# A change to a kernel

A Trainium2 kernel in Tile. Each change is traced through the code before it is run; then its result is given, and at the end why.

## The inputs

From the reference program:

~~~python
D_MODEL = 1024
BATCH = 1
SEQ = 256
DEPTH = 2
CHUNK = 64
Q_BLOCK = 128
EPS = 1e-5
CONV_K = 4
D_MIX = D_MODEL
D_FF = 2816
DA_HEADS = 4
DA_QK = D_MODEL // 32
DA_V = 2 * DA_QK
DA_ROT = DA_QK // 4
ROPE_THETA = 500000.0
M_HEADS = 8
M_HEADDIM = 64
M_INNER = M_HEADS * M_HEADDIM
M_GROUPS = 2
M_STATE = 128
G_HEADS = 4
G_DK = 64
G_DV = 64
ALPHA = (2.0 * DEPTH) ** 0.25
BETA_INIT = (8.0 * DEPTH) ** -0.25
IN_SIZES = (DA_HEADS * 2 * DA_QK, DA_HEADS * 2 * DA_QK, DA_HEADS * DA_V,
            M_INNER, M_INNER + 2 * M_GROUPS * M_STATE, M_HEADS,
            G_HEADS * G_DK, G_HEADS * G_DK, G_HEADS * G_DV, G_HEADS * G_DV, G_HEADS, G_HEADS)
D_IN = sum(IN_SIZES)
IN_SPLITS = tuple(int(s) for s in np.cumsum(IN_SIZES)[:-1])
kernel_name = 'chunk_causal_hybrid_head_groups'
_drawn_inputs = setup_inputs
def setup_inputs(seed: int = 0) -> dict:
    key = jax.random.key(seed)
    ks = iter(jax.random.split(key, 40))
    f32 = jnp.float32
    L = DEPTH
    def nrm(shape, scale):
        return jax.random.normal(next(ks), shape, f32) * scale
    def gain(shape):
        return 1.0 + nrm(shape, 0.02)
    def dt_bias_init(shape):
        u = jax.random.uniform(next(ks), shape, f32, minval=math.log(1e-3), maxval=math.log(1e-1))
        dt = jnp.exp(u)
        return dt + jnp.log(-jnp.expm1(-dt))
    def a_log_init(shape):
        return jnp.log(jax.random.uniform(next(ks), shape, f32, minval=1.0, maxval=16.0))
    return {
        'x': jax.random.normal(next(ks), (BATCH, SEQ, D_MODEL), f32),
        'ffn1_w_gu': nrm((L, D_MODEL, 2 * D_FF), D_MODEL ** -0.5),
        'ffn1_w_down': nrm((L, D_FF, D_MODEL), D_FF ** -0.5 * BETA_INIT),
        'ln1_g': gain((L, D_MODEL)),
        'ln1_b': nrm((L, D_MODEL), 0.02),
        'w_in': nrm((L, D_MODEL, D_IN), D_MODEL ** -0.5),
        'da_lambda': nrm((L, 4, DA_QK), 0.1),
        'da_subln_w': gain((L, DA_V)),
        'm_conv_w': nrm((L, CONV_K, M_INNER + 2 * M_GROUPS * M_STATE), CONV_K ** -0.5),
        'm_conv_b': nrm((L, M_INNER + 2 * M_GROUPS * M_STATE), 0.02),
        'm_dt_bias': dt_bias_init((L, M_HEADS)),
        'm_A_log': a_log_init((L, M_HEADS)),
        'm_D': gain((L, M_HEADS)),
        'm_norm_w': gain((L, M_INNER)),
        'g_conv_w': nrm((L, CONV_K, 2 * G_HEADS * G_DK + G_HEADS * G_DV), CONV_K ** -0.5),
        'g_A_log': a_log_init((L, G_HEADS)),
        'g_dt_bias': dt_bias_init((L, G_HEADS)),
        'g_norm_w': gain((L, G_DV)),
        'w_out': nrm((L, D_MIX, D_MODEL), D_MIX ** -0.5 * BETA_INIT),
        'ln2_g': gain((L, D_MODEL)),
        'ln2_b': nrm((L, D_MODEL), 0.02),
        'ffn2_w_gu': nrm((L, D_MODEL, 2 * D_FF), D_MODEL ** -0.5),
        'ffn2_w_down': nrm((L, D_FF, D_MODEL), D_FF ** -0.5 * BETA_INIT),
        'ln3_g': gain((L, D_MODEL)),
        'ln3_b': nrm((L, D_MODEL), 0.02),
    }
def setup_inputs(seed=0):
    import zlib
    import numpy as np
    out = dict(_drawn_inputs(seed))
    spreads = {}
    factors = {'da_lambda': 5.69,
     'da_subln_w': 8.0,
     'm_conv_b': 5.442,
     'm_D': 8.0,
     'm_norm_w': 7.591,
     'g_A_log': 4.391,
     'g_norm_w': 8.0}
    for name, (base, spread) in spreads.items():
        noise = np.random.default_rng([zlib.crc32(name.encode()), seed]).standard_normal(out[name].shape)
        drawn = base * np.exp(spread * noise) if base else spread * noise
        out[name] = __import__('jax').numpy.asarray(drawn.astype(out[name].dtype))
    for name, factor in factors.items():
        out[name] = (out[name] * factor).astype(out[name].dtype)
    return out
~~~

## The kernel

This version passes the check below. Parts that the changes do not touch are left out, as marked.

~~~python
import math
from contextlib import ExitStack
import numpy as np
import concourse.bass as bass
import concourse.tile as tile
from concourse import mybir
from concourse._compat import with_exitstack
F32 = mybir.dt.float32
F32R = mybir.dt.float32r
AF = mybir.ActivationFunctionType
ALU = mybir.AluOpType
AX = mybir.AxisListType
PE = mybir.EngineType.PE
P = 128
SEQ = 256
D = 1024
DFF = 2816
L = 2
KD = D // P
NCH = DFF // 256
EPS = 1e-5
ALPHA = (2.0 * L) ** 0.25
CONV_K = 4
SP = 2
NBIG, NHALF, NH, NS = 15, 7, 7, 36
LAG = 5
TSC = 2
SLOW = 0.9
PACE = {}
WORD = (0, 1, 6, 7, 2, 3, 4, 5)
NW = LAG + 2
NRAW = 5
C_ID, C_UT, C_SL, C_M1, C_LV = 0, 128, 256, 384, 512
LEVELS = (2, 4, 8, 16, 32)
C_COS = C_LV + 64 * len(LEVELS)
C_SEL = C_COS + 2 * 16
C_N = C_SEL + 2
WIN = (
    ("dqk", ((0, 512),), None),
    ("gd", ((512, 256), (3336, 8), (2304, 8)), None),
    ("qk0", ((2568, 128), (2312, 128)), (0, 128)),
    ("qk1", ((2696, 128), (2440, 128)), (0, 128)),
    ("v", ((2824, 256),), (0, 128)),
    ("m00", ((1280, 256),), (0, 128)),
    ("m01", ((1536, 256),), (0, 128)),
    ("m10", ((1792, 256),), (0, 128)),
    ("m11", ((2048, 256),), (0, 128)),
    ("mz", ((768, 512),), None),
    ("gz", ((3080, 256),), None),
)
def lambda_init(layer):
    return 0.8 - 0.6 * math.exp(-0.3 * layer)
def constants():
    c = np.zeros((P, C_N), np.float32)
    i = np.arange(P)
    c[:, C_ID : C_ID + P] = np.eye(P)
    c[:, C_UT : C_UT + P] = i[:, None] <= i[None, :]
    c[:, C_SL : C_SL + P] = i[:, None] > i[None, :]
    c[:, C_M1 : C_M1 + P] = -1.0 * ((i[:, None] + 1 == i[None, :]) & (i[:, None] % 2 == 0))
    for n, s in enumerate(LEVELS):
        cols = i[(i // s) % 2 == 0]
        rows = ((i // s) % 2 == 1)[:, None] & (i[:, None] // (2 * s) == cols[None, :] // (2 * s))
        c[:, C_LV + 64 * n : C_LV + 64 * (n + 1)] = rows
    freq = np.float32(500000.0) ** (-np.arange(0, 8, 2, dtype=np.float32) / np.float32(8))
    ang = np.arange(SEQ, dtype=np.float32)[:, None] * freq[None, :]
    cos, sin = np.cos(ang), np.sin(ang)
    for b in range(2):
        r = slice(b * P, (b + 1) * P)
        at = C_COS + 16 * b
        c[:, at : at + 16] = np.concatenate([cos[r], cos[r], -sin[r], sin[r]], 1)
    c[:, C_SEL : C_SEL + 2] = i[:, None] // 64 == np.arange(2)[None, :]
    return c
class Kernel:
    def __init__(self, ctx, tc, a, out):
        self.tc, self.nc, self.a, self.out = tc, tc.nc, a, out
        pool = lambda name, bufs, **kw: ctx.enter_context(tc.tile_pool(name=name, bufs=bufs, **kw))
        self.const = pool("const", 1)
        self.raw_p = pool("raw", NRAW)
        self.wh_p = pool("wh", NW)
        self.wl_p = pool("wl", NW)
        self.xt_p = pool("xt", 4)
        self.big_p = pool("big", NBIG)
        self.w_p = pool("w", NHALF)
        self.h_p = pool("h", NH)
        self.s_p = pool("s", NS)
        self.gb_p = pool("gb", 1)
        psum = dict(space=bass.MemoryType.PSUM)
        self.ps_p = pool("ps", 4, **psum)
        self.aux_p = pool("aux", 4, **psum)
        self.n = 0
    def name(self, s):
        self.n += 1
        return f"{s}_{self.n}"
    def big(self, shape, name, dt=F32):
        assert int(np.prod(shape)) <= 1024
        return self.big_p.tile([P, *shape], dt, tag="big", name=self.name(name))
    def w(self, shape, name, dt=F32):
        assert int(np.prod(shape)) <= 512
        return self.w_p.tile([P, *shape], dt, tag="w", name=self.name(name))
    def h(self, b, shape, name, dt=F32):
        assert int(np.prod(shape)) <= 256
        return self.h_p.tile([P, *shape], dt, tag="h", name=self.name(name))
    def s(self, b, n, name):
        assert n <= 48
        t = self.s_p.tile([P, 48], F32, tag="s", name=self.name(name))
        return t[:, :n]
    def aux(self, b, name):
        return self.aux_p.tile([P, 512], F32, tag="aux", name=self.name(name))
    def ps(self, name):
        return self.ps_p.tile([P, 512], F32, tag="ps", name=self.name(name))
    def setup(self):
        nc, a = self.nc, self.a
        c = self.const
        self.x = [c.tile([P, D], F32, name=f"x{b}") for b in range(2)]
        cst = c.tile([P, C_N], F32, name="cst")
        nc.sync.dma_start(cst[:, 0:P], a["cst"][:, 0:P])
        self.load_x(0)
        self.cst = cst
        self.ident = cst[:, C_ID : C_ID + P]
        self.UT = cst[:, C_UT : C_UT + P]
        self.SL = cst[:, C_SL : C_SL + P]
        self.M1 = cst[:, C_M1 : C_M1 + P]
        self.sel = cst[:, C_SEL : C_SEL + 2]
        self.neghalf = c.tile([P, 16], F32, name="neghalf")
        nc.gpsimd.memset(self.neghalf, -0.5)
    def load_x(self, b):
        for n in range(2):
            s = slice(n * 512, (n + 1) * 512)
            self.nc.sync.dma_start(self.x[b][:, s], self.a["x"][0, b * P : (b + 1) * P, s])
    def setup_late(self):
        nc, a = self.nc, self.a
        c = self.const
        nc.sync.dma_start(self.cst[:, P:], a["cst"][:, P:])
        yield 2
        def bc(name, n, *aps):
            t = c.tile([P, n], F32, name=name)
            at = 0
            for ap in aps:
                nc.sync.dma_start(t[:, at : at + ap.shape[0]], ap.partition_broadcast(P))
                at += ap.shape[0]
            return t
        self.bias12, self.nA, self.mD, self.mnw, self.gnw, self.subw, self.nlam = ([] for _ in range(7))
        rows = c.tile([P, P], F32, name="convrows")
        for l in range(L):
            r0 = 64 * l
            nc.sync.dma_start(rows[r0 : r0 + 32], a["m_conv_w"][l].rearrange("k (t c) -> (k t) c", c=P))
            nc.sync.dma_start(rows[r0 + 32 : r0 + 40], a["m_conv_b"][l].rearrange("(t c) -> t c", c=P))
            nc.sync.dma_start(rows[r0 + 40 : r0 + 64], a["g_conv_w"][l].rearrange("k (t c) -> (k t) c", c=P))
            yield 2
            self.bias12.append(bc(f"bias12_{l}", 12, a["g_dt_bias"][l], a["m_dt_bias"][l]))
# ... lines 151 to 160 left out
        ps = self.aux(0, "cwps")
        nc.tensor.transpose(ps[:, :P], rows, self.ident)
        self.cw = c.tile([P, P], F32, name="cw")
        nc.vector.tensor_copy(self.cw, ps[:, :P])
        for l in range(L):
# ... lines 166 to 169 left out
            for m in range(2):
                q = self.h(0, [32], "lq")
                nc.vector.tensor_mul(q, lp[:, l, 2 * m, :], lp[:, l, 2 * m + 1, :])
                nc.vector.tensor_reduce(pr[:, m : m + 1], q, axis=AX.X, op=ALU.add)
            e = self.s(0, 2, "lexp")
            nc.scalar.activation(e, pr, AF.Exp)
            lam = c.tile([P, 1], F32, name=f"lam_{l}")
            nc.vector.tensor_sub(lam, e[:, 0:1], e[:, 1:2])
            nc.vector.tensor_scalar(lam, lam, lambda_init(l), None, op0=ALU.add)
            self.nlam.append(lam)
    def mm3(self, ps, xh, xl, ws, start, stop):
        mm = self.nc.tensor.matmul
        for p, (wh, wl) in zip(ps, ws):
            mm(p, lhsT=xh, rhs=wh, start=start, stop=False)
            mm(p, lhsT=xh, rhs=wl, start=False, stop=False)
            if stop:
                mm(p, lhsT=xl, rhs=wh, start=False, stop=True)
            self.clock += 3 * wh.free_size() / 2400
        if not stop:
            for p, (wh, wl) in zip(ps, ws):
                mm(p, lhsT=xl, rhs=wh, start=False, stop=False)
    def split_from(self, src, hi, lo):
        self.nc.scalar.copy(hi, src)
        self.nc.vector.tensor_tensor(lo, src, hi.bitcast(F32), op=ALU.subtract)
    def transposes(self, srcs, ps):
        for n, t in enumerate(srcs):
            self.nc.tensor.transpose(ps[:, n * P : (n + 1) * P], t, self.ident)
            self.clock += 0.107
    def load(self, u):
        nc = self.nc
        raw = self.raw_p.tile([P, 1024], F32, tag="raw", name=self.name("raw"))
        if u["kind"] in ("gu", "win"):
# ... lines 202 to 204 left out
            k0 = u["part"] * ks * P
            for c0, n in u["cols"]:
                nc.sync.dma_start(
                    t[:, :, at : at + n], u["w"][k0 : k0 + ks * P, c0 : c0 + n].rearrange("(k p) n -> p k n", p=P)
                )
                at += n
            u["n"] = ks * width
        else:
            nc.sync.dma_start(raw, u["w"][u["k"] * P : (u["k"] + 1) * P, :])
            u["n"] = 1024
        u["raw"] = raw
    def split(self, u):
        raw, n = u["raw"], u["n"]
        wh = self.wh_p.tile([P, 1024], F32R, tag="wh", name=self.name("wh"))
        wl = self.wl_p.tile([P, 1024], F32R, tag="wl", name=self.name("wl"))
        for i in range(SP):
            h = slice(i * n // SP, (i + 1) * n // SP)
            self.split_from(raw[:, h], wh[:, h], wl[:, h])
        u["wh"], u["wl"] = wh, wl
    def ready(self, u, b):
        if u["kind"] in ("gu", "win"):
            n = u["part"] * u["ks"] // 4
            return all((u["seg"], n, i) in self.xready for i in ((0, 1) if u["both"] else (b,)))
        return (u["k"] // 2, b) in (self.hT if u["kind"] == "down" else self.mT)
    def job(self, u, b):
        wh, wl = u["wh"], u["wl"]
        if u["kind"] in ("gu", "win"):
            width, ks = u["width"], u["ks"]
            g = u["group"]
            if u["part"] == 0:
                g["ps", b] = [self.ps("ps") for _ in range(len(u["tiles"]) // 2 if u["both"] else 1)]
            banks = g["ps", b]
            last = u["part"] == KD // ks - 1
            if u["both"]:
                for i, c0 in enumerate(u["tiles"]):
                    o = banks[i // 2][:, 256 * (i % 2) : 256 * (i % 2) + 256]
                    for kk in range(ks):
                        k = u["part"] * ks + kk
                        xh, xl = (t[:, :, k % 4, :] for t in self.xT[k // 4])
                        s = slice(kk * width + c0, kk * width + c0 + P)
                        end = last and kk == ks - 1
                        for n, (a, x) in enumerate(((wh[:, s], xh), (wh[:, s], xl), (wl[:, s], xh))):
# ... lines 247 to 250 left out
                        self.clock += 3 * 256 / 2400
                    if i < len(u["tiles"]) - 1:
                        self.step()
                if last:
                    self.spawn(u["then"](u, *banks))
                return
            ps = banks[0][:, :width]
            for kk in range(ks):
                k = u["part"] * ks + kk
                xh, xl = (t[:, b, k % 4, :] for t in self.xT[k // 4])
                s = slice(kk * width, (kk + 1) * width)
                self.mm3([ps], xh, xl, [(wh[:, s], wl[:, s])], k == 0, k == KD - 1)
            if last:
                self.spawn(u["then"](u, b, ps))
        else:
            if u["first"]:
                self.po[b] = [self.ps("po") for _ in range(2)]
            parts = self.hT if u["kind"] == "down" else self.mT
            t, kk = parts[u["k"] // 2, b], u["k"] % 2
            ws = [(wh[:, n * 512 : (n + 1) * 512], wl[:, n * 512 : (n + 1) * 512]) for n in range(2)]
# ... lines 271 to 276 left out
    def spawn(self, chain):
        self.chains.append([self.clock, chain, 0])
        self.go(self.chains[-1])
        self.chains = [c for c in self.chains if c[0] is not None]
    def go(self, c):
        rest = next(c[1], None)
        pace = PACE.get(c[1].__name__, (SLOW,))
        c[0] = None if rest is None else self.clock + pace[min(c[2], len(pace) - 1)] * rest
        c[2] += 1
    def step(self):
        for c in list(self.chains):
            if c[0] is not None and c[0] <= self.clock:
                self.go(c)
        self.chains = [c for c in self.chains if c[0] is not None]
    def mm(self, out, lhsT, rhs, start=True, stop=True):
        self.nc.tensor.matmul(out, lhsT=lhsT, rhs=rhs, start=start, stop=stop)
        self.clock += max(0.213, rhs.free_size() * 4 / 2400)
    def load_gb(self, g, bb):
        nc = self.nc
        tg = self.gb_p.tile([P, D], F32, tag="g", name=self.name("g"))
        tb = self.gb_p.tile([P, D], F32, tag="b", name=self.name("b"))
        nc.sync.dma_start(tg, g.partition_broadcast(P))
        nc.sync.dma_start(tb, bb.partition_broadcast(P))
        self.gb = (tg, tb)
    def norm(self, b, po, scale, seg, last):
# ... lines 302 to 319 left out
        if not last:
            yield 5.5
            yield from self.make_xT(b, seg + 1)
    def rsqrt(self, b, ap, mul, add, n):
        nc = self.nc
        t = self.s(b, n, "rs")
        nc.gpsimd.tensor_scalar(t, ap, mul, add, op0=ALU.mult, op1=ALU.add)
        r = self.s(b, n, "rsq")
        nc.gpsimd.tensor_tensor(r, t, self.neghalf[:, :n], op=ALU.pow)
        return r
    def make_xT(self, b, seg):
# ... lines 331 to 333 left out
        for n in range(2):
            ps = self.aux(b, "xps")
            self.transposes([x[:, (4 * n + k) * P : (4 * n + k + 1) * P] for k in range(4)], ps)
            if b == 0:
                self.next_xT.append(
                    [self.xt_p.tile([P, 2, 4, P], F32R, tag="xt", name=self.name(s)) for s in ("xh", "xl")]
# ... lines 340 to 345 left out
    def to_parts(self, t, b, src, name):
        ps = self.aux(b, name + "ps")
        self.transposes([src[:, k * P : (k + 1) * P] for k in range(2)], ps)
        self.split_from(ps[:, : 2 * P].rearrange("p (k t) -> p k t", k=2), t[:, b, 0], t[:, b, 1])
    def both_parts(self, srcs, name):
        ps = self.aux(0, name + "ps")
        self.transposes([src[:, k * P : (k + 1) * P] for src in srcs for k in range(2)], ps)
        t = self.big([2, 2, 2, P], name, F32R)
        ps = ps.rearrange("p (b k t) -> p b k t", b=2, k=2)
        self.split_from(ps, t[:, :, 0], t[:, :, 1])
        return t
# ... lines 357 to 369 left out
    def after_gu2(self, u, *banks):
        nc = self.nc
        tmp = self.big([2, 2, 256], "sghh")
        sg, hh = tmp[:, 0], tmp[:, 1]
        for j, ps in enumerate(banks):
            nc.scalar.activation(sg[:, j], ps[:, 0:256], AF.Silu)
            nc.vector.tensor_mul(hh[:, j], ps[:, 256:512], sg[:, j])
        t = self.big([2, 2, 2, P], "hT", F32R)
        self.split_from(hh.rearrange("p j (b t) -> p b j t", b=2), t[:, :, 0], t[:, :, 1])
        yield 1.0
        for b in range(2):
            self.hT[u["c"], b] = t[:, b]
    def after_win(self, u, *rest):
        return getattr(self, "after_" + u["name"])(u["l"], *rest)
    def until(self, *keys):
        while any(k not in self.mx for k in keys):
            yield 0.3
    def conv(self, l, ps, acc, tiles, kind, name):
        nc = self.nc
        c0 = 64 * l + (0 if kind == "m" else 40)
        nt = 8 if kind == "m" else 6
        x = ps.rearrange("p (i t) -> p i t", i=2)
        col = lambda k, t: self.cw[:, c0 + k * nt + t : c0 + k * nt + t + 1]
        before = self.w([2, 256], name + "tap")
        for i, t in enumerate(tiles):
            if kind == "m":
                bias = self.cw[:, c0 + 32 + t : c0 + 33 + t]
                nc.scalar.activation(acc[:, i], x[:, i], AF.Identity, scale=col(3, t), bias=bias)
            else:
                nc.scalar.activation(acc[:, i], x[:, i], AF.Copy, scale=col(3, t))
            nc.scalar.activation(before[:, i, 1:], x[:, i, 0:255], AF.Copy, scale=col(2, t))
        a = acc[:, :, 1:]
        nc.vector.tensor_add(a, a, before[:, :, 1:])
        for i, t in enumerate(tiles):
            for k in (1, 0):
                d = 3 - k
                nc.vector.scalar_tensor_tensor(
                    acc[:, i, d:], in0=x[:, i, 0 : 256 - d], scalar=col(k, t), in1=acc[:, i, d:],
                    op0=ALU.mult, op1=ALU.add,
                )
        nc.scalar.activation(acc, acc, AF.Silu)
    def after_gd(self, l, b, ps):
        nc = self.nc
        if b == 0:
            self.dv = self.w([2, 256], "dv")
            self.gates = self.s(b, 32, "gates")
        nc.scalar.copy(self.gates[:, 16 * b : 16 * b + 16], ps[:, 256:272])
        nc.scalar.copy(self.dv[:, b], ps[:, 0:256])
        if b == 1:
            self.spawn(self.decays(l, self.gates.rearrange("p (b n) -> p b n", b=2)))
        yield 0.5
        self.mx["dv", b] = True
    def decays(self, l, hv):
        nc = self.nc
        ve = nc.vector
        stt = ve.scalar_tensor_tensor
        two = lambda t: t.rearrange("p (b n) -> p b n", b=2)
        be = self.s(0, 8, "be")
        nc.scalar.activation(two(be), hv[:, :, 0:4], AF.Exp, scale=-1.0)
        u = self.s(0, 24, "u")
        ve.tensor_tensor(two(u), hv[:, :, 4:16], self.bias12[l].unsqueeze(1).to_broadcast([P, 2, 12]), op=ALU.add)
        e = self.s(0, 24, "e")
        nc.scalar.activation(e, u, AF.Abs)
        nc.scalar.activation(e, e, AF.Exp, scale=-1.0)
        ve.tensor_scalar(be, be, 1.0, None, op0=ALU.add)
        beta = self.s(0, 8, "beta")
        ve.reciprocal(beta, be)
        yield 0.5
        d = self.s(0, 24, "d")
        ve.tensor_scalar(d, e, 2.0, None, op0=ALU.add)
        ve.reciprocal(d, d)
        z = self.s(0, 24, "z")
# ... lines 442 to 446 left out
        for k in (15.0, 13.0, 11.0, 9.0, 7.0, 5.0, 3.0):
            stt(q, in0=q, scalar=1.0 / k, in1=z2, op0=ALU.add, op1=ALU.mult)
        stt(q, in0=q, scalar=1.0, in1=z, op0=ALU.add, op1=ALU.mult)
        ve.tensor_scalar(u, u, 0.0, None, op0=ALU.max)
        sp = self.s(0, 24, "sp")
        stt(sp, in0=q, scalar=2.0, in1=u, op0=ALU.mult, op1=ALU.add)
        a12 = self.s(0, 24, "a12")
        ve.tensor_tensor(two(a12), two(sp), self.nA[l].unsqueeze(1).to_broadcast([P, 2, 12]), op=ALU.mult)
        yield 4
        ps = self.aux(0, "csps")
        self.mm(ps[:, 0:24], lhsT=self.UT, rhs=a12)
        self.mm(ps[:, 24:48], lhsT=self.SL, rhs=a12)
        ecs = self.s(0, 48, "ecs")
        nc.scalar.activation(ecs, ps[:, 0:48], AF.Exp)
        self.mx.update(beta=beta, dt=two(sp)[:, :, 4:12], ecs=two(ecs[:, 0:24]), erev=two(ecs[:, 24:48]))
        for n in range(3):
            ex = self.big([2, 4, P], "ex")
            for b in range(2):
                r = self.w([4, P], "ar")
                at = 12 * b + 4 * n
                ve.tensor_tensor(
                    r,
                    a12[:, at : at + 4].unsqueeze(2).to_broadcast([P, 4, P]),
                    self.UT.unsqueeze(1).to_broadcast([P, 4, P]),
                    op=ALU.mult,
                )
                yield 0.7
                pd = self.aux(b, "dps")
                self.mm(pd, lhsT=self.SL, rhs=r.rearrange("p h l -> p (h l)"))
                nc.scalar.activation(ex[:, b].rearrange("p h l -> p (h l)"), pd, AF.Exp)
            yield 0.6
            if n == 0:
                e8 = ex.rearrange("p b h l -> p (b h) l")
                ve.tensor_tensor(e8, e8, self.UT.unsqueeze(1).to_broadcast([P, 8, P]), op=ALU.mult)
            self.mx["E", n] = ex
    def after_v(self, l, ps):
        nc = self.nc
        vT = self.w([2, 256], "vT")
        self.conv(l, ps, vT, (4, 5), "g", "gv")
        yield 4
        pv = self.aux(0, "vtok")
        self.transposes([vT[:, k, b * P : (b + 1) * P] for b in range(2) for k in range(2)], pv)
        v = self.w([8, 64], "gv")
        nc.scalar.copy(v.rearrange("p h d -> p (h d)"), pv)
        yield 0.5
        self.mx["gv"] = v
    def after_qk0(self, l, ps):
        self.qk, self.sq = self.big([4, 256], "qk"), self.big([4, 256], "sq")
        self.conv(l, ps, self.qk[:, 0:2], (2, 0), "g", "gqk")
        self.nc.scalar.activation(self.sq[:, 0:2], self.qk[:, 0:2], AF.Square)
        yield 0
    def after_qk1(self, l, ps):
        self.conv(l, ps, self.qk[:, 2:4], (3, 1), "g", "gqk")
        self.nc.scalar.activation(self.sq[:, 2:4], self.qk[:, 2:4], AF.Square)
        yield 5
        self.spawn(self.delta(l, self.qk, self.sq))
    def delta(self, l, qk, sq):
        nc = self.nc
        ve = nc.vector
        yield from self.until("beta")
        beta = self.mx["beta"]
        blk = lambda b: slice(b * P, (b + 1) * P)
        pss = self.aux(0, "ssps")
        for b in range(2):
            for i in range(4):
                at = 8 * b + 2 * i
                self.mm(pss[:, at : at + 2], lhsT=sq[:, i, blk(b)], rhs=self.sel)
        ss = self.s(0, 16, "ss")
        ve.tensor_scalar(ss, pss[:, 0:16], 1e-6, None, op0=ALU.add)
        r8 = self.s(0, 16, "r8")
        nc.gpsimd.tensor_tensor(r8, ss, self.neghalf, op=ALU.pow)
        yield from self.until(("E", 0))
        ecs, erev, E = self.mx["ecs"], self.mx["erev"], self.mx["E", 0]
        pick = lambda t, a: t.rearrange("p (c a i) -> p c a i", c=4, a=2)[:, :, a, :]
        pair = lambda t: t.rearrange("p (c i) -> p c i", c=4)
        d, nk, rq = self.s(0, 8, "d"), self.s(0, 8, "nk"), self.s(0, 8, "rq")
        ve.tensor_tensor(pair(d), pick(r8, 0), pick(r8, 0), op=ALU.mult)
        ve.tensor_mul(d, d, beta)
        ve.tensor_tensor(pair(nk), pick(r8, 0), pick(ss, 0), op=ALU.mult)
        ve.tensor_scalar(pair(rq), pick(r8, 1), 0.125, None, op0=ALU.mult)
        LA = []
        for b in range(2):
            t = self.big([2, 2, 2, P], "LA")
            pl = [self.aux(b, "laps") for _ in range(2)]
            for j in range(2):
                for p in range(2):
                    o = slice(64 * p, 64 * p + 64)
                    self.mm(
                        pl[p][:, 256 * j : 256 * j + 256],
                        lhsT=qk[o, 2 * j, blk(b)],
                        rhs=qk[o, 2 * j : 2 * j + 2, blk(b)],
                    )
            for p in range(2):
                for j in range(2):
                    hd = 2 * j + p
                    ve.scalar_tensor_tensor(
                        t[:, p, j],
                        in0=pl[p][:, 256 * j : 256 * j + 256].rearrange("p (a t) -> p a t", a=2),
                        scalar=d[:, 4 * b + hd : 4 * b + hd + 1],
                        in1=E[:, b, hd : hd + 1, :].to_broadcast([P, 2, P]),
                        op0=ALU.mult,
                        op1=ALU.mult,
                    )
            LA.append(t)
            yield 0.5
        b4 = lambda t: t.unsqueeze(2).to_broadcast([P, 4, 64])
        x4 = self.h(0, [4, 64], "x4")
        de = self.s(0, 4, "de")
        ve.tensor_mul(de, d[:, 0:4], erev[:, 0, 0:4])
        pk = self.aux(0, "ktok")
        self.transposes([qk[:, 0, 0:P], qk[:, 2, 0:P]], pk)
        ve.tensor_tensor(x4, pk[:, 0:256].rearrange("p (h d) -> p h d", h=4), b4(de), op=ALU.mult)
        TT = yield from self.inverse(LA)
        yield from self.until("gv")
        rhs = self.w([8, 64], "rhs")
        ve.tensor_tensor(rhs, self.mx["gv"], nk.unsqueeze(2).to_broadcast([P, 8, 64]), op=ALU.mult)
        ne = self.s(0, 4, "ne")
        ve.tensor_scalar(ne, ecs[:, 1, 0:4], -1.0, None, op0=ALU.mult)
        go = self.w([8, 64], "go")
        oS = self.h(1, [4, 64], "oS")
        S = self.h(0, [2, 64], "S")
        for b in range(2):
            if b == 1:
                pr = [self.aux(b, "rps") for _ in range(2)]
                for a in range(2):
                    for j in range(2):
                        for p in range(2):
                            o = slice(64 * p, 64 * p + 64)
                            at = 128 * a + 64 * j
                            self.mm(pr[p][:, at : at + 64], lhsT=qk[o, 2 * j + a, blk(1)], rhs=S[o, j, :])
                for p in range(2):
                    for j in range(2):
                        hd = 2 * j + p
                        ve.scalar_tensor_tensor(
                            rhs[:, 4 + hd],
                            in0=pr[p][:, 64 * j : 64 * j + 64],
                            scalar=ne[:, hd : hd + 1],
                            in1=rhs[:, 4 + hd],
                            op0=ALU.mult,
                            op1=ALU.add,
                        )
                for p in range(2):
                    ve.tensor_tensor(
                        oS[:, p::2, :],
                        pr[p][:, 128:256].rearrange("p (j d) -> p j d", j=2),
                        ecs[:, 1, p:4:2].unsqueeze(2).to_broadcast([P, 2, 64]),
                        op=ALU.mult,
                    )
                yield 1.8
            vnew = self.h(b, [4, 64], "vnew")
            pn = self.aux(b, "vnps")
            for hd in range(4):
                self.mm(pn[:, 64 * hd : 64 * hd + 64], lhsT=TT[:, 4 * b + hd, :], rhs=rhs[:, 4 * b + hd, :])
            nc.scalar.copy(vnew.rearrange("p h d -> p (h d)"), pn[:, 0:256])
            yield 0.8
            if b == 0:
                pS = self.aux(b, "sps")
                for hd in range(4):
                    o = slice(64 * (hd % 2), 64 * (hd % 2) + 64)
                    j = hd // 2
                    self.mm(pS[o, 64 * j : 64 * j + 64], lhsT=x4[:, hd, :], rhs=vnew[:, hd, :])
                nc.scalar.copy(S.rearrange("p j d -> p (j d)"), pS[:, 0:P])
            po = self.aux(b, "ops")
            for hd in range(4):
                self.mm(po[:, 64 * hd : 64 * hd + 64], lhsT=LA[b][:, hd % 2, hd // 2, 1, :], rhs=vnew[:, hd, :])
            out = go[:, 4 * b : 4 * b + 4]
            if b == 0:
                nc.scalar.copy(out.rearrange("p h d -> p (h d)"), po[:, 0:256])
                yield 0.5
            else:
                ve.tensor_tensor(out, po[:, 0:256].rearrange("p (h d) -> p h d", h=4), oS, op=ALU.add)
        sq2 = self.w([8, 64], "sq2")
        nc.scalar.activation(sq2, go, AF.Square)
        gs = self.s(0, 8, "gss")
        ve.tensor_reduce(gs, sq2, axis=AX.X, op=ALU.add)
        ve.tensor_mul(gs, gs, rq)
        ve.tensor_mul(gs, gs, rq)
        r = self.rsqrt(0, gs, 1.0 / 64, EPS, 8)
        ve.tensor_mul(r, r, rq)
        yield 3.5
        ve.tensor_tensor(go, go, r.unsqueeze(2).to_broadcast([P, 8, 64]), op=ALU.mult)
        yield from self.until("gw")
        ve.tensor_mul(go, go, self.mx["gw"])
        yield 0.6
        t = self.both_parts([go[:, 4 * b : 4 * b + 4].rearrange("p h d -> p (h d)") for b in range(2)], "mT")
        yield 0.8
        for b in range(2):
            self.mT[3, b] = t[:, b]
    def inverse(self, LA):
        nc = self.nc
        ve = nc.vector
        TT = self.big([8, P], "TT")
        T = self.big([8, P], "T")
        flat = lambda t: t.rearrange("p h t -> p (h t)")
        LT = lambda e: LA[e // 4][:, e % 2, e % 4 // 2, 0, :]
        for b in range(2):
            ve.tensor_tensor(
                TT[:, 4 * b : 4 * b + 4, :].rearrange("p (j q) t -> p q j t", q=2),
                LA[b][:, :, :, 0, :],
                self.M1.unsqueeze(1).unsqueeze(1).to_broadcast([P, 2, 2, P]),
                op=ALU.mult,
            )
        ve.tensor_tensor(TT, TT, self.ident.unsqueeze(1).to_broadcast([P, 8, P]), op=ALU.add)
        lo, hi = slice(0, 64), slice(64, P)
        for n, s in enumerate(LEVELS):
            cols = lambda t, half: t.rearrange("p h (c x s) -> p h c x s", x=2, s=s)[:, :, :, half, :]
            col1 = lambda t, half: t.rearrange("p (c x s) -> p c x s", x=2, s=s)[:, :, half, :]
            view = lambda t: t.rearrange("p (h c s) -> p h c s", h=8, s=s)
            mask = self.cst[:, C_LV + 64 * n : C_LV + 64 * n + 64]
            G = self.big([8, P], "G")
            ve.memset(cols(G, 1), 0.0)
            ve.transpose(out=flat(T), in_=flat(TT))
            yield 4 if n == 0 else 2.3
            pg = self.aux(0, "gps")
            for e in range(8):
                self.mm(pg[:, 64 * e : 64 * e + 64], lhsT=LT(e), rhs=col1(T[:, e, :], 0))
            ve.tensor_tensor(
                cols(G, 0),
                view(pg),
                mask.rearrange("p (c s) -> p c s", s=s).unsqueeze(1).to_broadcast([P, 8, 64 // s, s]),
                op=ALU.mult,
            )
            yield 1.2
            if s == 32:
                pd = self.aux(0, "ups")
                for e in range(8):
                    self.mm(pd[lo, 32 * e : 32 * e + 32], lhsT=TT[lo, e, lo], rhs=G[lo, e, 0:32])
            pu = self.aux(0, "ups")
            for e in range(8):
                self.mm(pu[:, 64 * e : 64 * e + 64], lhsT=G[:, e, :], rhs=col1(TT[:, e, :], 1))
            if s == 32:
                dT = pd[lo, 0:256].rearrange("p (h s) -> p h s", h=8)
                ve.tensor_tensor(T[lo, :, 0:32], T[lo, :, 0:32], dT, op=ALU.subtract)
            ve.tensor_tensor(cols(TT, 1), cols(TT, 1), view(pu), op=ALU.subtract)
        yield 1.5
        pg = self.aux(0, "gps")
        for e in range(8):
            self.mm(pg[hi, 64 * e : 64 * e + 64], lhsT=LT(e)[lo, hi], rhs=T[lo, e, lo])
        G = self.w([8, 64], "G")
        nc.scalar.copy(G[hi].rearrange("p h s -> p (h s)"), pg[hi, :])
        yield 1.2
        pu = self.aux(0, "ups")
        for e in range(8):
            self.mm(pu[lo, 64 * e : 64 * e + 64], lhsT=G[hi, e, :], rhs=TT[hi, e, hi])
        ve.tensor_scalar(TT[lo, :, hi], pu[lo, :].rearrange("p (h s) -> p h s", h=8), -1.0, None, op0=ALU.mult)
        yield 1.2
        return TT
    def after_m00(self, l, ps):
        self.xsT = self.big([4, 256], "xsT")
        self.conv(l, ps, self.xsT[:, 0:2], (0, 1), "m", "mx")
        yield 0
    def after_m01(self, l, ps):
        nc = self.nc
        xsT = self.xsT
        self.conv(l, ps, xsT[:, 2:4], (2, 3), "m", "mx")
        yield 5
        yield from self.until("dt")
        dt, erev = self.mx["dt"], self.mx["erev"]
        b8 = lambda t: t.unsqueeze(2).to_broadcast([P, 8, 64])
        v8 = lambda t: t.rearrange("p (h d) -> p h d", h=8)
        xdt = self.big([2, 8, 64], "xdt")
        dx = self.big([2, 8, 64], "dx")
        for b in range(2):
            pt = self.aux(b, "xsps")
            self.transposes([xsT[:, k, b * P : (b + 1) * P] for k in range(4)], pt)
            nc.vector.tensor_tensor(xdt[:, b], v8(pt), b8(dt[:, b]), op=ALU.mult)
            nc.vector.tensor_tensor(dx[:, b], v8(pt), b8(self.mD[l]), op=ALU.mult)
            yield 1.4
        xdec = self.w([8, 64], "xdec")
        nc.gpsimd.tensor_tensor(xdec, xdt[:, 0], b8(erev[:, 0, 4:12]), op=ALU.mult)
        self.mx.update(xdt=xdt, dx=dx, xdec=xdec)
    def after_m10(self, l, ps):
        self.bc = self.big([4, 256], "bc")
        self.conv(l, ps, self.bc[:, 0:2], (4, 5), "m", "mbc")
        yield 0
    def after_m11(self, l, ps):
        nc = self.nc
        ve = nc.vector
# ... lines 725 to 728 left out
        for g in range(2):
            self.mm(pa[:, 256 * g : 256 * g + 256], lhsT=bc[:, g, 0:P], rhs=bc[:, 2 + g, :])
        pb = self.aux(1, "cbps")
        for g in range(2):
            self.mm(pb[:, P * g : P * g + P], lhsT=bc[:, g, P:256], rhs=bc[:, 2 + g, P:256])
        CB = self.w([2, 2, P], "CB")
        off = self.h(1, [2, P], "CBo")
        mask = self.UT.unsqueeze(1).to_broadcast([P, 2, P])
        pa = pa.rearrange("p (g b t) -> p g b t", g=2, b=2)
        ve.tensor_tensor(CB[:, :, 0], pa[:, :, 0], mask, op=ALU.mult)
        nc.scalar.copy(off, pa[:, :, 1])
        ve.tensor_tensor(CB[:, :, 1], pb[:, 0:256].rearrange("p (g t) -> p g t", g=2), mask, op=ALU.mult)
        yield from self.until(("E", 1), ("E", 2), "xdt", "xdec")
        xdt, dx = self.mx["xdt"], self.mx["dx"]
        M = [self.mx["E", 1 + g] for g in range(2)]
        for g in range(2):
            for b in range(2):
                ve.tensor_tensor(M[g][:, b], M[g][:, b], CB[:, g, b : b + 1].to_broadcast([P, 4, P]), op=ALU.mult)
        yield 2.5
        y = self.big([2, 8, 64], "y")
        for b in range(2):
            py = self.aux(b, "yps")
            for hd in range(8):
                self.mm(py[:, 64 * hd : 64 * hd + 64], lhsT=M[hd // 4][:, b, hd % 4, :], rhs=xdt[:, b, hd, :])
            ve.tensor_tensor(y[:, b], py.rearrange("p (h d) -> p h d", h=8), dx[:, b], op=ALU.add)
            yield 0.5
        pf = self.aux(1, "yfps")
        for g in range(2):
            self.mm(
                pf[:, 256 * g : 256 * g + 256],
                lhsT=off[:, g],
# ... lines 760 to 762 left out
        ve.tensor_tensor(
            t,
            pf.rearrange("p (h d) -> p h d", h=8),
            self.mx["ecs"][:, 1, 4:12].unsqueeze(2).to_broadcast([P, 8, 64]),
            op=ALU.mult,
        )
        ve.tensor_add(y[:, 1], y[:, 1], t)
        self.mx["y"] = y
    def after_mz(self, l, b, ps):
        nc = self.nc
        ve = nc.vector
        if b == 0:
            self.sz = self.big([2, 512], "sz")
        sz = self.sz
        nc.scalar.activation(sz[:, b], ps, AF.Silu)
        if b == 0:
            return
        yield 0.3
        yield from self.until("y")
        y = self.mx["y"].rearrange("p b h d -> p b (h d)")
        ss = self.s(b, 4, "mss")
# ... lines 784 to 792 left out
        for g in range(2):
            s = slice(256 * g, 256 * g + 256)
            for i in range(2):
                at = 2 * i + g
# ... lines 797 to 806 left out
    def after_dqk(self, l, b, ps):
        nc = self.nc
        ve = nc.vector
        qk = self.w([16, 32], "dqk")
        nc.scalar.copy(qk.rearrange("p g d -> p (g d)"), ps)
        tab = self.cst[:, C_COS + 16 * b : C_COS + 16 * b + 16]
        bc = lambda t: t.unsqueeze(1).to_broadcast([P, 16, t.shape[-1]])
        c1 = self.h(b, [16, 8], "rc")
        ve.tensor_tensor(c1, qk[:, :, 0:8], bc(tab[:, 0:8]), op=ALU.mult)
# ... lines 816 to 819 left out
        yield 3
        flat = qk.rearrange("p g d -> p (g d)")
        pt = self.aux(b, "dtps")
        self.transposes([flat[:, k * P : (k + 1) * P] for k in range(4)], pt)
        qT = self.h(b, [2, P], "dqT")
        nc.scalar.activation(qT.rearrange("p k t -> p (k t)"), pt[:, 0:256], AF.Copy, scale=32.0**-0.5)
        if b == 0:
            self.dkT = self.w([2, 2, P], "dkT")
        kT = self.dkT
        nc.scalar.copy(kT[:, b], pt[:, 256:512].rearrange("p (j t) -> p j t", j=2))
        nk = P * (b + 1)
        nmax = self.s(b, 8, "nmax")
        sums = self.s(b, 8, "sums")
        sm = []
        for i0 in (0, 2):
            yield 1.0
            pis = [self.aux(b, "scps") for _ in range(2)]
            for j in range(2):
                for i in range(2):
                    o = slice(32 * (i0 + i), 32 * (i0 + i) + 32)
                    self.mm(pis[i][:, j * nk : (j + 1) * nk], lhsT=qT[o, j, :], rhs=kT[o, 0 : b + 1, j, :])
            t2 = self.big([2, 2, nk], "sm")
            for i in range(2):
                p3 = pis[i][:, 0 : 2 * nk].rearrange("p (j k) -> p j k", j=2)
# ... lines 844 to 858 left out
        for hd in range(4):
# ... lines 860 to 891 left out
        ve.tensor_reduce(ss, sq, axis=AX.X, op=ALU.add)
# ... lines 893 to 898 left out
        ve.tensor_tensor(o, o, r.unsqueeze(2).to_broadcast([P, 4, 64]), op=ALU.mult)
        ve.tensor_tensor(o, o, self.subw[l].unsqueeze(1).to_broadcast([P, 4, 64]), op=ALU.mult)
# ... lines 901 to 906 left out
    def after_gz(self, l, b, ps):
        nc = self.nc
        if b == 0:
            self.gw = self.w([8, 64], "gw")
        gw = self.gw
        nc.scalar.activation(gw[:, 4 * b : 4 * b + 4].rearrange("p h d -> p (h d)"), ps, AF.Silu)
        if b == 1:
            nc.gpsimd.tensor_tensor(gw, gw, self.gnw[l].unsqueeze(1).to_broadcast([P, 8, 64]), op=ALU.mult)
            yield 1.0
            self.mx["gw"] = gw
# ... lines 917 to 965 left out
    def order(self, units):
# ... lines 967 to 970 left out
        out = []
        def phase(lo, hi, lag):
            at = [lo, lo]
            while at[1] < hi:
                b = 1 if at[0] == hi else int(at[0] - at[1] >= lag(at, hi))
                out.append((b, at[b], at[0] - at[1]))
                at[b] += 1
# ... lines 978 to 994 left out
        def prepare():
            if count["split"] < count["load"] and count["split"] - count["done"] < self.ahead:
                self.split(units[count["split"]])
                count["split"] += 1
            while count["load"] < len(units) and count["load"] - count["split"] < NRAW:
                self.load(units[count["load"]])
                count["load"] += 1
        def products(u, b):
            while not ("wh" in u and self.ready(u, b)):
                prepare()
                if self.chains:
                    self.clock = max(self.clock, min(c[0] for c in self.chains))
                    self.step()
            self.job(u, b)
            if b != 0:
                count["done"] += 1
            prepare()
            self.step()
# ... lines 1013 to 1030 left out
def hybrid_kernel(ctx: ExitStack, tc: tile.TileContext, args: dict, out: bass.AP):
    Kernel(ctx, tc, args, out).run()
_INS = [
# ... lines 1034 to 1037 left out
def build(nc, inputs):
    arrays, args = {}, {}
    given = {name: np.ascontiguousarray(inputs[name]) for name in _INS}
    given["cst"] = constants()
    for name, a in given.items():
        arrays[f"in_{name}_dram"] = a
        args[name] = nc.dram_tensor(f"in_{name}_dram", a.shape, mybir.dt.from_np(a.dtype), kind="ExternalInput").ap()
    out = nc.dram_tensor("out_0_dram", (1, SEQ, D), F32, kind="ExternalOutput").ap()
    with tile.TileContext(nc) as tc:
        hybrid_kernel(tc, args, out)
    return arrays
def kernel(**inputs):
    import concourse.bacc as bacc
    from concourse.bass_utils import run_bass_kernel_spmd
    nc = bacc.Bacc("TRN2", target_bir_lowering=False, num_devices=1)
    arrays = build(nc, inputs)
    r = run_bass_kernel_spmd(nc, [arrays], core_ids=[0])
    return r.results[0]["out_0_dram"]
~~~

## The check

Each version is built for the chip and then run in the instruction-level simulator with its race detector on. The run must end, and the outputs must be finite and agree with the reference within bounds. A version can fail by a data race, a semaphore race, a deadlock, NaN or inf, wrong values, a read of memory that it has not written, or a refusal by the build. The simulator fills memory that was never written with NaN and refuses most reads of bytes that still belong to an earlier tile. Tile gives a tile its slot at its first write; tiles of one tag take their slots in the order in which the code first writes them, while other ready work may be reordered; a deadlock over slots is found when the kernel is built.

## Change 1, to the kernel above

~~~diff
--- before.py
+++ after.py
@@ -22,17 +22,17 @@
 ALPHA = (2.0 * L) ** 0.25
 CONV_K = 4
 SP = 2
-NBIG, NHALF, NH, NS = 15, 7, 7, 36
+NBIG, NHALF, NH, NS = 14, 10, 6, 36
 LAG = 5
 TSC = 2
 SLOW = 0.9
 PACE = {}
-WORD = (0, 1, 6, 7, 2, 3, 4, 5)
+WORD = (0, 1, 2, 3, 4, 5, 6, 7)
 NW = LAG + 2
 NRAW = 5
-C_ID, C_UT, C_SL, C_M1, C_LV = 0, 128, 256, 384, 512
+C_ID, C_UT, C_SL, C_M1, C_I64, C_LV = 0, 128, 256, 384, 448, 512
 LEVELS = (2, 4, 8, 16, 32)
-C_COS = C_LV + 64 * len(LEVELS)
+C_COS = C_LV + 32 * len(LEVELS)
 C_SEL = C_COS + 2 * 16
 C_N = C_SEL + 2
 WIN = (
@@ -56,11 +56,12 @@
     c[:, C_ID : C_ID + P] = np.eye(P)
     c[:, C_UT : C_UT + P] = i[:, None] <= i[None, :]
     c[:, C_SL : C_SL + P] = i[:, None] > i[None, :]
-    c[:, C_M1 : C_M1 + P] = -1.0 * ((i[:, None] + 1 == i[None, :]) & (i[:, None] % 2 == 0))
+    r, q = i[:, None] % 64, np.arange(64)[None, :]
+    c[:, C_M1 : C_M1 + 64] = -1.0 * ((r + 1 == q) & (r % 2 == 0))
+    c[:, C_I64 : C_I64 + 64] = r == q
     for n, s in enumerate(LEVELS):
-        cols = i[(i // s) % 2 == 0]
-        rows = ((i // s) % 2 == 1)[:, None] & (i[:, None] // (2 * s) == cols[None, :] // (2 * s))
-        c[:, C_LV + 64 * n : C_LV + 64 * (n + 1)] = rows
+        cols = q[:, (q[0] // s) % 2 == 0]
+        c[:, C_LV + 32 * n : C_LV + 32 * (n + 1)] = ((r // s) % 2 == 1) & (r // (2 * s) == cols // (2 * s))
     freq = np.float32(500000.0) ** (-np.arange(0, 8, 2, dtype=np.float32) / np.float32(8))
     ang = np.arange(SEQ, dtype=np.float32)[:, None] * freq[None, :]
     cos, sin = np.cos(ang), np.sin(ang)
@@ -119,7 +120,8 @@
         self.ident = cst[:, C_ID : C_ID + P]
         self.UT = cst[:, C_UT : C_UT + P]
         self.SL = cst[:, C_SL : C_SL + P]
-        self.M1 = cst[:, C_M1 : C_M1 + P]
+        self.M1 = cst[:, C_M1 : C_M1 + 64]
+        self.ident64 = cst[:, C_I64 : C_I64 + 64]
         self.sel = cst[:, C_SEL : C_SEL + 2]
         self.neghalf = c.tile([P, 16], F32, name="neghalf")
         nc.gpsimd.memset(self.neghalf, -0.5)
@@ -556,7 +558,8 @@
         pk = self.aux(0, "ktok")
         self.transposes([qk[:, 0, 0:P], qk[:, 2, 0:P]], pk)
         ve.tensor_tensor(x4, pk[:, 0:256].rearrange("p (h d) -> p h d", h=4), b4(de), op=ALU.mult)
-        TT = yield from self.inverse(LA)
+        TT, X = yield from self.inverse(LA)
+        lo, hi = slice(0, 64), slice(64, P)
         yield from self.until("gv")
         rhs = self.w([8, 64], "rhs")
         ve.tensor_tensor(rhs, self.mx["gv"], nk.unsqueeze(2).to_broadcast([P, 8, 64]), op=ALU.mult)
@@ -596,7 +599,10 @@
             vnew = self.h(b, [4, 64], "vnew")
             pn = self.aux(b, "vnps")
             for hd in range(4):
-                self.mm(pn[:, 64 * hd : 64 * hd + 64], lhsT=TT[:, 4 * b + hd, :], rhs=rhs[:, 4 * b + hd, :])
+                e, c = 4 * b + hd, slice(64 * hd, 64 * hd + 64)
+                self.mm(pn[lo, c], lhsT=TT[lo, e, :], rhs=rhs[lo, e, :])
+                self.mm(pn[hi, c], lhsT=TT[hi, e, :], rhs=rhs[hi, e, :], stop=False)
+                self.mm(pn[hi, c], lhsT=X[lo, e, :], rhs=rhs[lo, e, :], start=False)
             nc.scalar.copy(vnew.rearrange("p h d -> p (h d)"), pn[:, 0:256])
             yield 0.8
             if b == 0:
@@ -635,62 +641,64 @@
     def inverse(self, LA):
         nc = self.nc
         ve = nc.vector
-        TT = self.big([8, P], "TT")
-        T = self.big([8, P], "T")
+        TT = self.w([8, 64], "TT")
+        T = self.w([8, 64], "T")
         flat = lambda t: t.rearrange("p h t -> p (h t)")
         LT = lambda e: LA[e // 4][:, e % 2, e % 4 // 2, 0, :]
+        lo, hi = slice(0, 64), slice(64, P)
         for b in range(2):
-            ve.tensor_tensor(
-                TT[:, 4 * b : 4 * b + 4, :].rearrange("p (j q) t -> p q j t", q=2),
-                LA[b][:, :, :, 0, :],
-                self.M1.unsqueeze(1).unsqueeze(1).to_broadcast([P, 2, 2, P]),
-                op=ALU.mult,
-            )
-        ve.tensor_tensor(TT, TT, self.ident.unsqueeze(1).to_broadcast([P, 8, P]), op=ALU.add)
-        lo, hi = slice(0, 64), slice(64, P)
+            for o in (lo, hi):
+                ve.tensor_tensor(
+                    TT[o, 4 * b : 4 * b + 4, :].rearrange("p (j q) t -> p q j t", q=2),
+                    LA[b][o, :, :, 0, o],
+                    self.M1[o].unsqueeze(1).unsqueeze(1).to_broadcast([64, 2, 2, 64]),
+                    op=ALU.mult,
+                )
+        ve.tensor_tensor(TT, TT, self.ident64.unsqueeze(1).to_broadcast([P, 8, 64]), op=ALU.add)
         for n, s in enumerate(LEVELS):
             cols = lambda t, half: t.rearrange("p h (c x s) -> p h c x s", x=2, s=s)[:, :, :, half, :]
             col1 = lambda t, half: t.rearrange("p (c x s) -> p c x s", x=2, s=s)[:, :, half, :]
             view = lambda t: t.rearrange("p (h c s) -> p h c s", h=8, s=s)
-            mask = self.cst[:, C_LV + 64 * n : C_LV + 64 * n + 64]
-            G = self.big([8, P], "G")
+            mask = self.cst[:, C_LV + 32 * n : C_LV + 32 * n + 32]
+            G = self.w([8, 64], "G")
             ve.memset(cols(G, 1), 0.0)
             ve.transpose(out=flat(T), in_=flat(TT))
-            yield 4 if n == 0 else 2.3
+            yield 4 if n == 0 else 1.5
             pg = self.aux(0, "gps")
             for e in range(8):
-                self.mm(pg[:, 64 * e : 64 * e + 64], lhsT=LT(e), rhs=col1(T[:, e, :], 0))
+                for o in (lo, hi):
+                    self.mm(pg[o, 32 * e : 32 * e + 32], lhsT=LT(e)[o, o], rhs=col1(T[o, e, :], 0))
             ve.tensor_tensor(
                 cols(G, 0),
-                view(pg),
-                mask.rearrange("p (c s) -> p c s", s=s).unsqueeze(1).to_broadcast([P, 8, 64 // s, s]),
+                view(pg[:, 0:256]),
+                mask.rearrange("p (c s) -> p c s", s=s).unsqueeze(1).to_broadcast([P, 8, 32 // s, s]),
                 op=ALU.mult,
             )
-            yield 1.2
-            if s == 32:
-                pd = self.aux(0, "ups")
-                for e in range(8):
-                    self.mm(pd[lo, 32 * e : 32 * e + 32], lhsT=TT[lo, e, lo], rhs=G[lo, e, 0:32])
+            yield 0.8
             pu = self.aux(0, "ups")
             for e in range(8):
-                self.mm(pu[:, 64 * e : 64 * e + 64], lhsT=G[:, e, :], rhs=col1(TT[:, e, :], 1))
+                for o in (lo, hi):
+                    self.mm(pu[o, 32 * e : 32 * e + 32], lhsT=G[o, e, :], rhs=col1(TT[o, e, :], 1))
             if s == 32:
-                dT = pd[lo, 0:256].rearrange("p (h s) -> p h s", h=8)
+                for e in range(8):
+                    self.mm(pu[lo, 256 + 32 * e : 288 + 32 * e], lhsT=TT[lo, e, :], rhs=G[lo, e, 0:32])
+                dT = pu[lo, 256:512].rearrange("p (h s) -> p h s", h=8)
                 ve.tensor_tensor(T[lo, :, 0:32], T[lo, :, 0:32], dT, op=ALU.subtract)
-            ve.tensor_tensor(cols(TT, 1), cols(TT, 1), view(pu), op=ALU.subtract)
-        yield 1.5
+            ve.tensor_tensor(cols(TT, 1), cols(TT, 1), view(pu[:, 0:256]), op=ALU.subtract)
+        yield 1.2
         pg = self.aux(0, "gps")
         for e in range(8):
-            self.mm(pg[hi, 64 * e : 64 * e + 64], lhsT=LT(e)[lo, hi], rhs=T[lo, e, lo])
+            self.mm(pg[hi, 64 * e : 64 * e + 64], lhsT=LT(e)[lo, hi], rhs=T[lo, e, :])
         G = self.w([8, 64], "G")
         nc.scalar.copy(G[hi].rearrange("p h s -> p (h s)"), pg[hi, :])
-        yield 1.2
+        yield 0.8
         pu = self.aux(0, "ups")
         for e in range(8):
-            self.mm(pu[lo, 64 * e : 64 * e + 64], lhsT=G[hi, e, :], rhs=TT[hi, e, hi])
-        ve.tensor_scalar(TT[lo, :, hi], pu[lo, :].rearrange("p (h s) -> p h s", h=8), -1.0, None, op0=ALU.mult)
-        yield 1.2
-        return TT
+            self.mm(pu[lo, 64 * e : 64 * e + 64], lhsT=G[hi, e, :], rhs=TT[hi, e, :])
+        X = self.w([8, 64], "X")
+        ve.tensor_scalar(X[lo], pu[lo, :].rearrange("p (h s) -> p h s", h=8), -1.0, None, op0=ALU.mult)
+        yield 0.8
+        return TT, X
     def after_m00(self, l, ps):
         self.xsT = self.big([4, 256], "xsT")
         self.conv(l, ps, self.xsT[:, 0:2], (0, 1), "m", "mx")
~~~

### Trace

1. The hunks in order.
- Pool depths: tag "big" 15 to 14, "w" 7 to 10, "h" 7 to 6; `WORD` becomes the identity order.
- Constants: `M1` shrinks to 64 columns, `ident64` sits at 448, level masks are 32 wide, `C_COS` = 512 + 160 = 672, `C_N` = 706.
- `setup`: the new views `self.M1` and `self.ident64` of `cst`.
- `delta`: `inverse` returns `TT, X`; the `pn` product per head becomes three matmuls into one "aux" bank, on halves `lo` and `hi`.
- `inverse`: `TT`, `T`, `G` move from "big" to "w" with shape [8, 64]; `pg` and `pu` are written per half; `dT` moves into `pu[lo, 256:512]`; `X` is a new "w" tile.

2. Space. One "big" slot less frees 4096 bytes, three "w" slots add 6144, one "h" slot less frees 1024, and `cst` drops from 866 to 706 columns, 640 bytes. Net growth is 384 bytes per partition. The total cannot be formed, since parts of `setup_late` are left out.

3. Constants. `M1` covers 384 to 448, `ident64` 448 to 512, the masks 512 to 672; nothing overlaps. `nc.sync.dma_start(self.cst[:, P:], a["cst"][:, P:])` writes all of them. With s = 2, `cols` has shape (1, 32) and `r` (128, 1), so each mask is [128, 32]; partition 66 has r = 2, an odd block, and selects columns 0 and 1. At s = 32, r = 32..63 selects columns 0..31. Each half gets the old diagonal block of the mask.

4. Are `TT`, `T`, `G` fully written before being read? The loop over b and o writes `TT[o, 4 * b : 4 * b + 4, :]` for all partitions and heads. Both inputs start at the same partition `o`. `ve.transpose` on 512 columns works on 32 by 32 blocks; head boundaries fall on multiples of 64, so blocks stay inside a head. `G` gets `cols(G, 1)` by memset and `cols(G, 0)` from `view(pg[:, 0:256])`; heads 0 to 7 fill columns 0..32 up to 224..256 on both halves. `X[lo]` is the only part written and `X[lo, e, :]` the only part read. The last `G` is written and read on `hi` alone.

5. Values. The final `pu[lo]` is `G[hi].T @ TT[hi]`, the old `TT[lo, :, hi]` block, so `X` holds it. Old `pn` was `TT.T @ rhs`: rows `lo` get `TT[lo,lo].T rhs[lo]`, and rows `hi` get `TT[hi,hi].T rhs[hi]` plus `TT[lo,hi].T rhs[lo]`; the `hi,lo` block was zero. The three new matmuls are these three terms. At s = 32, `dT` reads `TT` before the final subtract, which is traced later, so the old operand is kept.

6. Written-bits in `pn`. For hd = 0: `pn[lo, 0:64]` starts and clears quadrants 0 and 1; `pn[hi, 0:64]` starts and clears quadrants 2 and 3; the third matmul has `start=False` and finds its bits set, so it adds. For hd = 1 the start on `pn[hi, 64:128]` clears the bank's bits in quadrants 2 and 3 after head 0's group has ended, and data stay. hd = 3 ends at column 256, the range that `nc.scalar.copy` reads. The accumulation flags are sound.

7. Row tiles in the level loop. The Trainium skill, "PSUM — Partial Sum Buffer", states that different column tiles may write disjoint partitions of one bank together, that different row tiles must not access one bank at once without software synchronisation, and that two such writes into one bank and quadrant were measured to collide. The row tile follows the operands' start partition. In `self.mm(pg[o, 32 * e : 32 * e + 32], lhsT=LT(e)[o, o], ...)`, e = 0 gives row tile 0 writing quadrants 0 and 1, then row tile 64 writing quadrants 2 and 3, in the same bank. The quadrants are disjoint, so the measured collision is not met, but the bank-wide wording is. The `pu` loop has the same form. In the s = 32 trip, `pu[lo, 256 + 32 * e : ...]` uses row tile 0 on quadrants 0 and 1, the same tile as the other `lo` writes. This stays a suspicion that depends on whether the rule counts by bank or by quadrant.

8. Row tiles in `pn`. Is there a pair that collides under either count? The second matmul has `lhsT=TT[hi, e, :], rhs=rhs[hi, e, :]`, operands from partition 64, row tile 64. The third has `lhsT=X[lo, e, :], rhs=rhs[lo, e, :]`, operands from partition 0, row tile 0. Both are K = 64, M = 64, one tiling mode, and both write `pn[hi, c]`: the same bank, quadrants 2 and 3, the same 64 columns. They are neighbours on TensorE. The Trainium skill, "TensorE: Matmul & The Clock Gate", states that matmuls of distinct row groups run concurrently, starting a few nanoseconds apart, so program order does not keep their writes apart. Tile gives two TensorE instructions queue order only, which does not suffice across row tiles of one tiling mode that write the same bank and quadrant. No line places a wait between the two. The kernel avoids this elsewhere on purpose: `pl = [self.aux(b, "laps") for _ in range(2)]` and `pr` give each row tile `p` its own tile. The pair occurs for hd = 0..3, b = 0 and 1, in both layers, and the next head's `pn[hi]` start follows the previous `X` matmul with only a `lo` write between. This is a PSUM bank conflict on every schedule.

9. Slots of "w". `inverse` now holds `TT`, `T` and one or two `G` during the levels, then `TT`, `G`, `X`; `delta` adds `rhs` and `go` while `TT` and `X` live. That is up to four or five against three more slots. `dv`, `dkT`, `gv`, `xdec`, `CB`, `gw` and the conv taps share the tag. "big" loses three users and one slot; "h" loses a slot with no user removed, and `delta` holds `x4`, `oS`, `S`, `vnew`. Whether ten and six suffice turns on `order`, `run` and the use of `WORD`, which are left out; a slot cycle cannot be shown from the printed lines.

10. Removed block. The `pd` tile goes, with one "aux" allocation; the subtract on `T` now reads `pu`, and Tile orders it after the writes to that bank. The shorter `yield` values alter trace order only; `until` still guards `gv` and `gw`.

11. Weighing. Values, coverage and written-bits close. A slot deadlock or a lack of space would come first, at build, but both are only possible. The row-tile conflict is certain: at the latest in the `pn[hi, c]` pair of step 8, and earlier at the first `pg` loop if the bank counts as a whole. The version is expected to fail with a PSUM bank conflict between TensorE row tiles.

Verdict before the run: it fails with a data race (chance of passing: 17 in 100).

### Result

The version failed with a data race.

~~~text
PsumBankConflict: PSUM bank conflict (core 0): PE WRITE(vnps_550_3643) and the earlier PE WRITE(vnps_550_3643) both use PSUM bank 4, partitions 64-95, and nothing orders them: the earlier instruction is PE instruction #2071 and engine PE is only synchronized with PE instructions through #2051. PSUM collision: two Tensor Engine matmuls from different row tiles (stationary operands at SBUF partitions 64 and 0, tiling mode 64x64) write the same PSUM bank quadrant (partitions 64-127 and 64-127) without ordering. The PE array runs different row tiles of one tiling mode concurrently; on trn2 this is NRT error 1004 (PSUM_COLLISION) at 4 or more fp32 columns per matmul and silently wrong sums at 1-2 columns.
Prior Instruction I-3645 :  PE Matmult out=[dt.float32@vnps_550_3643_set+32768:[[512, 64], [1, 64]]] in=[dt.float32@rhs_544_3635_set+32768:[[512, 64], [1, 64]], dt.float32@TT_468_3006_set+32768:[[512, 64], [1, 64]]] start_tensor_calc=True stop_tensor_calc=False tile_size=(64, 64) tile_position=(64, 64) 
Current Instruction I-3646 :  PE Matmult out=[dt.float32@vnps_550_3643_set+32768:[[512, 64], [1, 64]]] in=[dt.float32@rhs_544_3635_set:[[512, 64], [1, 64]], dt.float32@X_539_3609_set:[[512, 64], [1, 64]]] start_tensor_calc=False stop_tensor_calc=True tile_size=(64, 64) tile_position=(0, 64) 
~~~

## Trying a fix

Step 8 found it: PE I-3645 (`TT`, SBUF partition 64) and I-3646 (`X`, partition 0) write `vnps_550_3643`, bank 4, partitions 64-127. Both terms need one row tile: `X[hi]` takes `TT[hi]`, giving one K = 128 product. The printed level loops keep their row tiles in disjoint quadrants.

~~~diff
--- before.py
+++ after.py
@@ -602,6 +602,5 @@
                 e, c = 4 * b + hd, slice(64 * hd, 64 * hd + 64)
                 self.mm(pn[lo, c], lhsT=TT[lo, e, :], rhs=rhs[lo, e, :])
-                self.mm(pn[hi, c], lhsT=TT[hi, e, :], rhs=rhs[hi, e, :], stop=False)
-                self.mm(pn[hi, c], lhsT=X[lo, e, :], rhs=rhs[lo, e, :], start=False)
+                self.mm(pn[hi, c], lhsT=X[:, e, :], rhs=rhs[:, e, :])
             nc.scalar.copy(vnew.rearrange("p h d -> p (h d)"), pn[:, 0:256])
             yield 0.8
@@ -698,4 +697,5 @@
         X = self.w([8, 64], "X")
         ve.tensor_scalar(X[lo], pu[lo, :].rearrange("p (h s) -> p h s", h=8), -1.0, None, op0=ALU.mult)
+        ve.tensor_copy(X[hi], TT[hi])
         yield 0.8
         return TT, X
~~~

Each `pn[hi, c]` now has one writer with 128 contraction rows, the form `pS[o, ...]` already uses, and `pn[lo, c]` stays in other quadrants. The sum equals the old two terms, since `X` holds both blocks. No tile is added, and the build already accepted the slots. The remaining risks are the checker's view of neighbouring 64-row and 128-row products in one bank, and a later fault that the stop hid. Passing is likely. Chance of passing: 88 in 100.

The patched version passed the check.

The run confirms the cure on the checker; the patched version was not run on a chip. The accumulation of two row tiles on `pn[hi, c]` is gone, and one product over 128 partitions takes its place. Given up is the half-depth split of the `hi` rows, and each call of `inverse` has one more Vector copy. No wait between two matmuls is added; the product needs both Vector writes to `X`.

## Why change 1 failed

The rule comes from the checker's message and from the Trainium skill, "PSUM — Partial Sum Buffer": TensorE writes from different row tiles of one tiling mode into one bank and quadrant need software ordering. Before the change each head had one matmul over all 128 partitions, so no row tiles met.

A chip would be harmed: skill and message both give error 1004 at four or more fp32 columns, and these matmuls write 64.

The trace in hindsight. Step 8 decided it and holds. Step 5 drops a sign: the old `TT[lo, :, hi]` block is minus the final `pu[lo]`, and `X[lo]` holds that negated value, so its conclusion about `X` stands. The doubt of step 7 is settled for the checker only: the `pg` and `pu` loops raised no report before `pn`, and the patched version keeps them and passes. Whether two row tiles on disjoint quadrants of one bank are safe on a chip was not run. Steps 2 and 9 rested on left-out lines (`setup_late`, `order`, `run`); the version was built, so space and slots sufficed. Step 2 recounts as 6144 − 4096 − 1024 − 640 = 384.

To carry over. When one 128-partition matmul is split into an accumulation over partition halves, compare the operands' start partitions for every TensorE write to the same PSUM bank and quadrant. Different row tiles of one tiling mode there need a cure, such as one full-depth matmul, separate PSUM tiles, or a wait or an explicit drain between them, even when the start and stop flags are right.
